# A change to a kernel

A Trainium2 kernel in raw Bass. Each change is traced through the code before it is run; then its result is given, and at the end why.

## The inputs

From the reference program:

~~~python
D_MODEL = 1024
BATCH = 1
SEQ = 256
DEPTH = 1
CHUNK = 64
EXPAND = 2
E_A = EXPAND * D_MODEL // 2
E_B = EXPAND * D_MODEL // 2
A_GROUPS = 8
A_BLOCK = 128
B_GROUPS = 8
CONV_WIDTH = 31
PLE_DIM = 256
NORM_EPS = 1e-6
LN_EPS = 1e-5
N_IN = 3 * E_A + 3 * E_B + 2 * D_MODEL
SPLIT_IDX = [E_A, 2 * E_A, 3 * E_A, 3 * E_A + E_B, 3 * E_A + 2 * E_B,
             3 * E_A + 3 * E_B, 3 * E_A + 3 * E_B + D_MODEL]
HEAD_DIM = 64
N_HEADS_A = 8
N_HEADS_B = 8
D_A = N_HEADS_A * HEAD_DIM
D_B = N_HEADS_B * HEAD_DIM
N_IDX_HEADS = 8
IDX_DIM = 64
D_RNN = 512
N_RNN_BLOCKS = 8
RNN_BLOCK = D_RNN // N_RNN_BLOCKS
CONV_WIDTH_2 = 4
LRU_C = 8.0
D_FF = 4 * D_MODEL
MOBA_BLOCK = 256
MOBA_TOPK = 3
DSA_MAX_TOPK = 256
Q_BLOCK = 128
N_BUCKETS = 32
MAX_DISTANCE = 128
N_BRANCHES = 3
N_ATTN_HEADS = N_HEADS_A + N_HEADS_B
EPS = 1e-6
NEG = -1e30
D_IN = sum(IN_SPLITS)
IN_OFFSETS = tuple(int(o) for o in np.cumsum(IN_SPLITS)[:-1])
_drawn_inputs = setup_inputs
def setup_inputs(seed=0):
    out = dict(first_inputs(seed))
    for name, value in second_inputs(seed + 1).items():
        if name != "x":
            out[name + "_2"] = value
    return out
def setup_inputs(seed=0):
    import zlib
    import numpy as np
    out = dict(_drawn_inputs(seed))
    spreads = {}
    factors = {'b_in': 3.315,
     'a_ln_g': 3.936,
     'a_ln_b': 6.404,
     'b_conv_b': 4.24,
     'b_gn_g': 3.392,
     'b_gn_b': 6.577,
     'ple_norm_g': 9.977,
     'b_r_2': 8.0,
     'b_i_2': 7.289,
     'a_bs': 2.895}
    for name, (base, spread) in spreads.items():
        noise = np.random.default_rng([zlib.crc32(name.encode()), seed]).standard_normal(out[name].shape)
        drawn = base * np.exp(spread * noise) if base else spread * noise
        out[name] = __import__('jax').numpy.asarray(drawn.astype(out[name].dtype))
    for name, factor in factors.items():
        out[name] = (out[name] * factor).astype(out[name].dtype)
    return out
~~~

## The kernel

This version passes the check below. Parts that the changes do not touch are left out, as marked.

~~~python
import numpy as np
import concourse.bass as bass
from concourse import mybir
from contextlib import ExitStack
F32 = mybir.dt.float32
F32R = mybir.dt.float32r
ALU = mybir.AluOpType
ACT = mybir.ActivationFunctionType
P = 128
S = 256
D = 1024
KD = D // P
NR = S // P
# ... lines 14 to 16 left out
DH = 64
HEADS = 8
# ... lines 19 to 28 left out
UW = 2048
SLOTS = 3
LRU_C = 8.0
C_BIN, C_NORM, C_CONVB, C_GNG, C_GNB, C_PLE, C_FIN, C_MIX = 0, 64, 72, 80, 88, 96, 104, 112
# ... lines 33 to 46 left out
FIRST = {}
for _c, (_kind, _j) in enumerate(UNITS):
    if _j == 0:
        FIRST[_kind] = _c
# ... lines 51 to 55 left out
POOL_WORDS = 1024
# ... lines 57 to 78 left out
def block_program(nc, I, onehot, causal, scratch, out):
    ctx = ExitStack()
    with ctx:
# ... lines 82 to 90 left out
        b_hi, b_lo = sb("b_hi", [P, KD, S], F32R), sb("b_lo", [P, KD, S], F32R)
        c_hi, c_lo = sb("c_hi", [P, NT, S], F32R), sb("c_lo", [P, NT, S], F32R)
        xT = sb("xT", [P, KD, S])
        abc = sb("abc", [P, 3 * UW])
        x_rows = abc[:, 0:UW].rearrange("p (r n) -> p r n", r=NR)
        v_rows = x_rows
        mix = abc[:, 0:UW].rearrange("p (t s) -> p t s", t=KD)
        gate_a = mix
        xn = abc[:, UW:2 * UW].rearrange("p (t s) -> p t s", t=KD)
        u_act = abc[:, UW:2 * UW].rearrange("p (t s) -> p t s", t=KD)
        gate_b = u_act
        conv = abc[:, 2 * UW:3 * UW].rearrange("p (t s) -> p t s", t=KD)
        sq1 = conv
        gates2 = abc[:, :].rearrange("p (t s) -> p t s", t=3 * KD)
        xcc = abc[:, 0:1024].rearrange("p (t s) -> p t s", t=NT)
        lru_r = abc[:, 1024:2048].rearrange("p (t s) -> p t s", t=NT)
        lru_i = abc[:, 2048:3072].rearrange("p (t s) -> p t s", t=NT)
        lru_a = abc[:, 3072:4096].rearrange("p (t s) -> p t s", t=NT)
# ... lines 109 to 114 stand in the diff
        qi = reg_d[:, 0:1024].rearrange("p (t s) -> p t s", t=NT)
        ki = reg_d[:, 1024:1280]
        score = reg_d[:, 1280:1664]
        keep = reg_d[:, 1664:2048]
        z = [reg_d[:, 0:384], reg_d[:, 384:768]]
        reg_e = sb("reg_e", [P, UW])
# ... lines 121 to 125 left out
        relb_sb = reg_e[0:32, 1792:1808]
        heads_sb = reg_e[0:32, 1808:1808 + P]
        qa = reg_e[:, 0:1024].rearrange("p (t s) -> p t s", t=NT)
        ka = reg_e[:, 1024:2048].rearrange("p (t s) -> p t s", t=NT)
# ... lines 130 to 137 stand in the diff
        kb = reg_f[:, 1024:2048].rearrange("p (t s) -> p t s", t=NT)
        relu_t = [reg_f[:, 0:384], reg_f[:, 384:768]]
        reg_w = sb("reg_w", [P, UW])
# ... lines 141 to 145 left out
        fin_bc = reg_w[:, 0:1024]
# ... lines 147 to 157 left out
        ones_r = ones[:, :].bitcast(F32R)
# ... lines 159 to 170 left out
        r_col = sb("r_col", [P, NR])
        wi = sb("wi", [P, NR, HEADS])
        top8 = sb("top8", [P, NR, HEADS])
        ssq = sb("ssq", [P, NR])
        rinv = sb("rinv", [P, NR])
        rstd = sb("rstd", [P, NR])
        diag = tmp[:, 1, 0:S].rearrange("p (r n) -> p r n", r=NR)
        table_probe = sb("table_probe", [1, 1])
        bn = sb("bn", [P, NR, 4, 6])
        mv = sb("mv", [P, NR, 2])
# ... lines 181 to 186 stand in the diff
        rr = sb("rr", [P, 16, NR])
        sums = ctx.enter_context(nc.psum_tensor("sums", [P, 4, 512], F32))
        U = [sums[:, i, :] for i in range(SLOTS)]
        M = [ctx.enter_context(nc.psum_tensor(f"misc{i}", [P, 512], F32)) for i in range(4)] + [sums[:, 3, :]]
        names = """loaded0 loaded1 loaded2 wiT_ready wi_T wi_ready x_loaded0 x_loaded1 vec_loaded vec2_loaded early_loaded
            late_loaded consts hi_ready lo_ready multiplied act_drained dve_drained vchain achain
# ... lines 193 to 196 left out
            ya_lo yb_hi yb_lo mg_hi mg_lo x1_hi x1_lo sq_ready ms_ready r1_std gate_sig x2_ready
            b2_hi b2_lo sq12 ms2_ready s2_std s3_pre s3_std rb_ready rcol_T rcol_ready gfree dots
            relu_done sc_step bias_rows_T rv_ready heads_ready sq_summed y_mm pool_lo_ready scratch_stored
# ... lines 200 to 207 stand in the diff
        bias_reloaded = [sems["bias_reloaded0"], sems["bias_reloaded1"]]
        Sm = sems
        block = ctx.enter_context(nc.Block())
        def unit_words(c):
            kind = UNITS[c][0]
            return {"ple": 1024, "ple2": 1024}.get(kind, UW)
        def ring_view(ring, c):
            kind = UNITS[c][0]
            if kind == "ki":
                return ring[:, c % SLOTS, :].rearrange("p (k n) -> p k n", k=KD)[:, :, 0:DH + HEADS]
            return ring[:, c % SLOTS, 0:unit_words(c)]
        off1 = {"u": 0, "v": 1024, "za": 2048, "ab": 3072, "ag": 4096, "zb": 5120, "ga": 6144, "gb": 7168}
        off2 = {"qa": 0, "ka": 512, "va": 1024, "qb": 1536, "kb": 2048, "vb": 2560, "qi": 3072, "ki": 3584,
                "wi": 3648, "xc": 3656, "yc": 4168, "g2": 4680}
# ... lines 222 to 266 left out
        def _(sy):
# ... lines 268 to 270 left out
            def load(c):
                if c >= SLOTS:
                    sy.wait_ge(Sm["lo_ready"], lo_count(c - SLOTS))
                    if shared(c - SLOTS):
                        sy.wait_ge(Sm["pool_lo_ready"], pool_count(c - SLOTS))
# ... lines 276 to 283 left out
                sy.dma_start(dst, unit_source(c)).then_inc(loaded[c % SLOTS], 16)
            for c in range(LOOP0):
# ... lines 286 to 290 left out
                if c == 1:
                    sy.dma_start(ws_rows, I["a_ws"][0].rearrange("g i j -> i g j")).then_inc(Sm["early_loaded"], 16)
                    sy.dma_start(bs_bc, I["a_bs"][0].partition_broadcast(P)).then_inc(Sm["early_loaded"], 16)
                    sy.dma_start(bias_v, I["b_in"][:, 1024:2048]).then_inc(Sm["early_loaded"], 16)
                    sy.dma_start(p_rows, I["p"][0, 0].rearrange("(r p) k -> p r k", p=P)
                                 ).then_inc(Sm["early_loaded"], 16)
                if c == FIRST["pb"] + 1:
                    sy.wait_ge(Sm["yb_ready"], 4)
                    sy.dma_start(causal_sb, causal).then_inc(Sm["late_loaded"], 16)
                    sy.dma_start(onehot_sb, onehot).then_inc(Sm["late_loaded"], 16)
                    sy.dma_start(relb_sb, I["rel_bias_2"]).then_inc(Sm["late_loaded"], 16)
                    sy.wait_ge(Sm["gfree"], 1)
# ... lines 303 to 307 left out
                if c == FIRST["wo"]:
                    sy.wait_ge(Sm["pv_mm"], 2 * HEADS)
                    sy.dma_start(fin_bc, I["final_norm_g_2"].partition_broadcast(P)).then_inc(Sm["late_loaded"], 16)
                if c == FIRST["gate"]:
                    sy.wait_ge(Sm["rv_ready"], 2)
                    sy.dma_start(scratch, rv_sb.rearrange("p (a u) -> p a u", a=1).to_broadcast([P, P // COPIES, BW])
                                 ).then_inc(Sm["scratch_stored"], 16)
                    sy.wait_ge(Sm["scratch_stored"], 16)
                if c == FIRST["gate"] + 1:
                    load_bias(sy, 0)
                    load_bias(sy, 1)
            with sy.Fori(0, LOOP_PAIRS // PAIRS_A_TURN) as i:
                for q in range(PAIRS_A_TURN):
                    for half in range(2):
                        c = LOOP0 + 2 * q + half
                        sy.wait_ge(Sm["lo_ready"], 6 * i + lo_count(c - SLOTS))
                        if half == 0:
# ... lines 325 to 329 left out
                        sy.dma_start(dst, src).then_inc(loaded[c % SLOTS], 16)
            c = LOOP0 + 2 * LOOP_PAIRS
            sy.wait_ge(Sm["lo_ready"], lo_count(c - SLOTS))
# ... lines 333 to 339 stand in the diff
        @block.gpsimd
        def _(gp):
            for t, val in ((ident, 0.0), (ones, 1.0), (o128, 1.0 / P), (o1024, 1.0 / D)):
                gp.memset(t[:, :], val).then_inc(Sm["consts"], 1)
            gp.memset(sel_var[:, :, :], 0.0).then_inc(Sm["consts"], 1)
            gp.memset(sel_bc[:, :, :], 0.0).then_inc(Sm["consts"], 1)
            gp.wait_ge(Sm["consts"], 6)
            gp.affine_select(out=ident[:, :], in_=ident[:, :], compare_op=ALU.not_equal, fill=1.0, base=0,
                             pattern=[[-1, P]], channel_multiplier=1).then_inc(Sm["consts"], 1)
            gp.affine_select(out=sel_var[:, :, :], in_=sel_var[:, :, :], compare_op=ALU.not_equal, fill=1.0 / P,
                             base=0, pattern=[[1, NT], [-1, NT]], channel_multiplier=0).then_inc(Sm["consts"], 1)
# ... lines 351 to 356 stand in the diff
                    gp.memset(w_gates, 0.0).then_inc(Sm["gfree"], 1)
                if shared(c):
                    gp.wait_ge(Sm["hi_ready"], c + 1)
                    for w0 in (0, POOL_WORDS) if pool_alone(c) else (POOL_WORDS,):
                        cols = slice(w0, w0 + POOL_WORDS)
                        gp.tensor_tensor(wlo[:, c % SLOTS, cols], raw[:, c % SLOTS, cols],
                                         whi[:, c % SLOTS, cols].bitcast(F32), ALU.subtract
                                         ).then_inc(Sm["pool_lo_ready"], 1)
                if FIRST["out"] + 2 < c <= FIRST["out"] + 5:
                    n = c - FIRST["out"] - 2
                    gp.wait_ge(Sm["sq_ready"], n + 1)
                    if n > 1:
                        gp.wait_ge(Sm["sq_summed"], n - 1)
                    gp.tensor_tensor(sq1[:, 0:2, :], sq1[:, 0:2, :], sq1[:, 2 * n:2 * n + 2, :], ALU.add
# ... lines 371 to 374 left out
                if kind == "ag":
                    gp.wait_ge(Sm["act_drained"], c - 1)
# ... lines 377 to 381 left out
                elif kind == "za":
                    gp.wait_ge(Sm["act_drained"], c - 1)
                    gp.tensor_tensor(u_act[:, 2 * j:2 * j + 2, :], u_act[:, 2 * j:2 * j + 2, :],
                                     tmp[:, (8 + j) % 3, :].rearrange("p (t s) -> p t s", t=2), ALU.mult
                                     ).then_inc(Sm["u_gated"], 1)
            for n in range(1, 4):
                gp.wait_ge(Sm["sq1_done"], n + 1)
                if n > 1:
                    gp.wait_ge(Sm["sq1_summed"], n - 1)
                gp.tensor_tensor(sq1[:, 0:2, :], sq1[:, 0:2, :], sq1[:, 2 * n:2 * n + 2, :], ALU.add
                                 ).then_inc(Sm["sq1_summed"], 1)
                gp.wait_ge(Sm["sq2_done"], n + 1)
                if n > 1:
                    gp.wait_ge(Sm["sq2_summed"], n - 1)
                gp.tensor_tensor(sq2[:, 0:2, :], sq2[:, 0:2, :], sq2[:, 2 * n:2 * n + 2, :], ALU.add
                                 ).then_inc(Sm["sq2_summed"], 1)
            gp.wait_ge(Sm["km_ready"], 2)
            for h in range(HEADS):
                wait_bias(gp, h // 2)
                if h >= 2:
                    gp.wait_ge(Sm["z_ready"], h - 1)
                bt = bias_t[:, (h // 2) % 2, h % 2, :]
                gp.tensor_tensor(bkm[h % 2][:, 0:S], bt, keep[:, 0:S], ALU.add).then_inc(Sm["bkm_ready"], 1)
                gp.tensor_tensor(bkm[h % 2][:, S:S + P], bt[:, P:S], keep[:, S:S + P], ALU.add
                                 ).then_inc(Sm["bkm_ready"], 1)
                if h % 2:
                    pair = h // 2 + 2
                    gp.wait_ge(Sm["bkm_ready"], 2 * (h + 1))
                    load_bias(gp, pair)
            for pair in range(6, 8):
                gp.wait_ge(Sm["z_ready"], 2 * (pair - 1))
                load_bias(gp, pair)
        @block.scalar
        def _(act):
            chain = [0]
            def link(ins):
                chain[0] += 1
                ins.then_inc(Sm["achain"], 1)
                act.wait_ge(Sm["achain"], chain[0])
# ... lines 421 to 427 left out
            for r in range(NR):
                act.wait_ge(Sm[f"x_loaded{r}"], 16)
                act.activation(abc[:, 2 * UW + D * r:2 * UW + D * (r + 1)], x_rows[:, r, :], ACT.Square,
                               accum_out=ssq[:, r:r + 1]).then_inc(Sm["ssq_ready"], 1)
            act.wait_ge(Sm["rinv_ready"], 1)
            act.activation(rstd[:, :], rinv[:, :], ACT.Sqrt).then_inc(Sm["rstd_ready"], 1)
            hi(0)
            for k in range(KD):
                act.wait_ge(Sm["xn_ready"], k + 1)
                act.activation(a_hi[:, k, :], xn[:, k, :], ACT.Copy).then_inc(Sm["in_hi"], 1)
            hi(1)
            def drain_tiles(c, dst, func, col):
                act.wait_ge(Sm["multiplied"], c + 1)
                for n in range(2):
                    ins = act.activation(dst(n), U[c % SLOTS][:, S * n:S * n + S], func,
                                         bias=vec[:, col + n:col + n + 1])
# ... lines 444 to 447 left out
            def take_tmp():
# ... lines 449 to 452 left out
                elif n >= 11:
                    act.wait_ge(Sm["u_gated"], n - 10)
                return n % 3
            def gn_square(b):
                act.wait_ge(Sm["d_ready"], 2 * (b + 1))
                act.activation(gn_sq, conv[:, 4 * b:4 * b + 4, :], ACT.Square).then_inc(Sm["gsq_ready"], 1)
            def gn_std(b):
                act.wait_ge(Sm["gvar_ready"], b + 1)
                act.activation(gs, M[2][0:NT, 0:S], ACT.Sqrt, bias=LN_EPS).then_inc(Sm["gstd_ready"], 1)
            def gn_silu(b):
                act.wait_ge(Sm["hn_ready"], 2 * (b + 1))
                for t in range(4 * b, 4 * b + 4):
                    act.activation(conv[:, t, :], conv[:, t, :], ACT.Silu, bias=vec[:, C_GNB + t:C_GNB + t + 1],
                                   scale=vec[:, C_GNG + t:C_GNG + t + 1]).then_inc(Sm["silu_ready"], 1)
            for c in range(1, FIRST["pa"] + 1):
# ... lines 468 to 497 left out
                if c == 2:
                    act.wait_ge(Sm["pT_ready"], 1)
                    act.activation(c_hi[:, 0:2, :], M[4][:, :].rearrange("p (k s) -> p k s", k=2), ACT.Copy
# ... lines 501 to 506 stand in the diff
                        act.wait_ge(Sm["wsT_ready"], h + 1)
                        ins = act.activation(wsT[:, 4 * h:4 * h + 4, :],
                                             M[h][:, :].rearrange("p (g i) -> p g i", g=4), ACT.Copy)
                        ins.then_inc(Sm["wsT_sb"], 1)
                if c == FIRST["u"] + 1:
                    act.wait_ge(Sm["vvar_ready"], 1)
                    act.activation(rstd[:, :], rinv[:, :], ACT.Sqrt).then_inc(Sm["vstd_ready"], 1)
                if kind == "zb":
                    act.wait_ge(Sm["y_a"], j + 1)
                    act.activation(b_hi[:, 2 * j:2 * j + 2, :], mix[:, 2 * j:2 * j + 2, :], ACT.Copy
# ... lines 517 to 536 left out
            for j in range(4):
                hi(FIRST["pb"] + 2 + j)
                act.wait_ge(Sm["mg_added"], j + 1)
# ... lines 540 to 542 left out
            act.wait_ge(Sm["lam_abs"], 1)
            act.activation(sp[:, 1, :], sp[:, 0, :], ACT.Exp, scale=-1.0).then_inc(Sm["lam_exp"], 1)
# ... lines 545 to 556 left out
            act.activation(r3_bc[:, :], M[4][:, 0:S], ACT.Sqrt, bias=EPS).then_inc(Sm["r1_std"], 1)
# ... lines 558 to 561 left out
            for j in range(4):
# ... lines 563 to 569 left out
                act.activation(sq1[:, 2 * j:2 * j + 2, :], xT[:, 2 * j:2 * j + 2, :], ACT.Square
                               ).then_inc(Sm["sq1_done"], 1)
                for k in (2 * j, 2 * j + 1):
                    ins = act.activation(sq2[:, k, :], xT[:, k, :], ACT.Square, scale=vec[:, C_FIN + k:C_FIN + k + 1])
                ins.then_inc(Sm["sq2_done"], 1)
# ... lines 575 to 583 left out
            def exps(h):
                act.wait_ge(Sm["z_ready"], h + 1)
                for r, cols in ((1, slice(0, S)), (0, slice(S, S + P))):
                    act.activation(z[h % 2][:, cols], z[h % 2][:, cols], ACT.Exp, bias=nmx[:, h, r:r + 1],
                                   accum_out=rs[:, h, r:r + 1]).then_inc(Sm["exp_done"], 1)
# ... lines 589 to 597 left out
            for c in range(FIRST["qi"] + 1, FIRST["pc2"] + 1):
# ... lines 599 to 607 left out
                if c == LRU_AT + 1:
                    for t in range(NT):
                        act.wait_ge(Sm["ri_ready"], t + 1)
                        act.activation(lru_r[:, t, :], M[t][:, 0:S], ACT.Sigmoid, bias=vec2[:, D_BR + t:D_BR + t + 1])
                        act.activation(lru_i[:, t, :], M[t][:, S:2 * S], ACT.Sigmoid,
                                       bias=vec2[:, D_BI + t:D_BI + t + 1]).then_inc(Sm["ri_act"], 1)
# ... lines 614 to 645 left out
            for j in range(6):
                if j < 4:
                    hi(FIRST["pc2"] + 3 + j)
                if j >= 4:
                    for half in range(2):
                        n = 2 * (j - 4) + half
                        act.wait_ge(Sm["mg_added"], 4 + n + 1)
                        act.activation(b_hi[:, 2 * n:2 * n + 2, :], merged[:, 2 * n:2 * n + 2, :], ACT.Copy,
                                       scale=0.5).then_inc(Sm["m2_hi"], 1)
# ... lines 655 to 677 left out
            def hi_at(slot, count_loaded, count_mult):
                act.wait_ge(loaded[slot], count_loaded)
                act.wait_ge(Sm["multiplied"], count_mult)
                act.activation(whi[:, slot, :], raw[:, slot, :], ACT.Copy).then_inc(Sm["hi_ready"], 1)
            def loop_body(i, last=False):
                for q in range(PAIRS_A_TURN):
                    for half in range(2):
                        c = LOOP0 + 2 * q + half
                        n = c + 2
                        if not (last and n > LOOP0 + 6):
                            hi_at(n % SLOTS, 32 * i + 16 * (n // SLOTS + 1), 6 * i + (n - SLOTS + 1))
                        if half == 1:
                            act.wait_ge(Sm["multiplied"], 6 * i + c)
                            act.wait_ge(Sm["h_lo"], 3 * i + q + 1)
                            act.activation(tmp[:, 0, :].rearrange("p (t s) -> p t s", t=2), sums[:, 2:4, S:2 * S],
                                           ACT.Copy).then_inc(Sm["act_drained"], 1)
                            act.wait_ge(Sm["sq_up"], 3 * i + q + 2)
                            b = 2 * ((q + 1) % 3)
                            act.activation(b_hi[:, b:b + 2, :], tmp[:, 1, :].rearrange("p (t s) -> p t s", t=2),
                                           ACT.Copy).then_inc(Sm["h_hi"], 1)
            with act.Fori(0, LOOP_PAIRS // PAIRS_A_TURN - 1) as i:
                loop_body(i)
# ... lines 700 to 710 stand in the diff
            def link(ins):
                chain[0] += 1
                ins.then_inc(Sm["vchain"], 1)
                ve.wait_ge(Sm["vchain"], chain[0])
            def col(t, n):
                return t[:, n:n + 1]
            def lo(c):
# ... lines 718 to 720 left out
                dst, src, part = ring_view(wlo, c), ring_view(raw, c), ring_view(whi, c)
                if shared(c):
                    dst, src, part = (ap[:, 0:UW - POOL_WORDS] for ap in (dst, src, part))
                ve.tensor_tensor(dst, src, part.bitcast(F32), ALU.subtract).then_inc(Sm["lo_ready"], 1)
            def split_lo(dst, src, part, done):
                ve.tensor_tensor(dst, src, part.bitcast(F32), ALU.subtract).then_inc(Sm[done], 1)
# ... lines 727 to 760 left out
            def conv_taps(n):
                for _ in range(n):
# ... lines 763 to 773 left out
                    if k == 0:
                        ve.wait_ge(Sm["h_ready"], pair + 2)
                        ve.tensor_scalar(dst, h_pad[:, t, 0:S], col(w_conv, t), col(vec, C_CONVB + t),
                                         ALU.mult, ALU.add).then_inc(Sm["tap"], 1)
                    else:
                        ve.scalar_tensor_tensor(dst, h_pad[:, t, k:k + S], col(w_conv, k * KD + t), acc,
                                                ALU.mult, ALU.add).then_inc(Sm["tap"], 1)
# ... lines 781 to 871 left out
                ve.tensor_tensor(dst, two(U[c % SLOTS][:, :]), by, ALU.mult).then_inc(Sm["dve_drained"], 1)
# ... lines 873 to 900 left out
                ve.tensor_tensor(tiles, tiles, two(tmp[:, j % 3, :]), ALU.add).then_inc(Sm["mg_added"], 1)
# ... lines 902 to 908 left out
            ve.scalar_tensor_tensor(sp[:, 0, :], lam, -1.0, lam, ALU.mult, ALU.max).then_inc(Sm["lam_abs"], 1)
# ... lines 910 to 925 left out
                ve.tensor_scalar(sp[:, 7, :], sp[:, 6, :], -LRU_C, None, ALU.mult).then_inc(Sm["lam_ready"], 1)
# ... lines 927 to 933 left out
                ve.tensor_tensor(tiles, tiles, two(U[c % SLOTS][:, :]), ALU.add).then_inc(Sm["dve_drained"], 1)
# ... lines 935 to 959 left out
            for j in range(4):
# ... lines 961 to 973 left out
                ve.tensor_tensor(tiles, tiles, two(tmp[:, j % 3, :]), ALU.add).then_inc(Sm["x2_ready"], 1)
# ... lines 975 to 978 left out
            ve.tensor_tensor(r8_bc[:, :], M[0][:, 0:S], r8_bc[:, :], ALU.add).then_inc(Sm["s3_pre"], 1)
# ... lines 980 to 985 left out
            def score_step(h):
                ve.wait_ge(Sm["relu_done"], h + 1)
                for r, cols in ((1, slice(0, S)), (0, slice(S, S + P))):
# ... lines 989 to 992 left out
                    else:
                        ve.wait_ge(Sm["sc_step"], 2 * h - (r == 1))
                        ve.scalar_tensor_tensor(score[:, cols], relu_t[h % 2][:, cols], wi[:, r, h:h + 1],
                                                score[:, cols], ALU.mult, ALU.add).then_inc(Sm["sc_step"], 1)
            topk = [0]
            def top_rounds(n):
                for _ in range(n):
# ... lines 1000 to 1002 left out
                    for r, v in views:
                        ve.wait_ge(Sm["km_step"], 4 * i - (r == 1)) if i else ve.wait_ge(Sm["sc_step"], 18)
                        ve.max(top8[:, r, :], v).then_inc(Sm["km_step"], 1)
                    for r, v in views:
                        ve.wait_ge(Sm["km_step"], 4 * i + 2 - (r == 1))
                        ve.match_replace(v, top8[:, r, :], v, TAKEN).then_inc(Sm["km_step"], 1)
            def logits(h):
# ... lines 1010 to 1020 left out
                for r, cols, b in ((1, slice(0, S), b1), (0, slice(S, S + P), b0)):
                    ve.tensor_tensor_reduce(out=z[h % 2][:, cols], in0=M[h % 2][:, cols], in1=b, scale=1.0,
                                            scalar=-3.4e38, op0=ALU.add, op1=ALU.max, accum_out=mx[:, h, r:r + 1]
                                            ).then_inc(Sm["mx_ready"], 1)
                ve.wait_ge(Sm["mx_ready"], 2 * (h + 1))
                ve.tensor_scalar(nmx[:, h, :], mx[:, h, :], -1.0, None, ALU.mult).then_inc(Sm["z_ready"], 1)
            def normalise(h):
                ve.wait_ge(Sm["exp_done"], 2 * (h + 1))
                link(ve.reciprocal(rr[:, h, :], rs[:, h, :]))
                for r, cols in ((1, slice(0, S)), (0, slice(S, S + P))):
                    ve.tensor_scalar(z[h % 2][:, cols], z[h % 2][:, cols], rr[:, h, r:r + 1], None, ALU.mult
# ... lines 1032 to 1035 left out
            for c in range(FIRST["qi"] + 1, FIRST["pc2"] + 1):
                kind, j = UNITS[c - 1]
                lo(c + 2)
                d = c - 1
# ... lines 1040 to 1057 stand in the diff
                    drain(d, xc[:, 2 * j:2 * j + 2, TAPS2 - 1:TAPS2 - 1 + S], bc)
                elif kind == "yc":
                    drain(d, two(tmp[:, j, :]), bc)
                elif kind in ("kb", "ka", "qb", "qa"):
                    dst = {"kb": kb, "ka": ka, "qb": qb, "qa": qa}[kind]
                    if kind == "qa" and j == 0:
# ... lines 1064 to 1066 left out
                elif kind in ("vb", "va"):
                    dst = vb if kind == "vb" else va
                    ve.wait_ge(Sm["multiplied"], d + 1)
                    for r in range(NR):
                        ins = ve.tensor_scalar(dst[:, r, S * j:S * j + S], U[d % SLOTS][:, S * r:S * r + S],
                                               r_col[:, r:r + 1], None, ALU.mult)
# ... lines 1073 to 1079 left out
                if kind == "qi" and j == 1:
                    ve.wait_ge(Sm["s2_std"], 1)
                    link(ve.reciprocal(r2_bc[:, :], r2_bc[:, :]))
                    for k in range(KD):
                        ve.scalar_tensor_tensor(xT[:, k, :], xT[:, k, :], col(vec, C_FIN + k), r2_bc[:, :],
                                                ALU.mult, ALU.mult).then_inc(Sm["x3_ready"], 1)
# ... lines 1086 to 1088 left out
                if c == IDX_AT + 4:
                    for r, cols in ((1, slice(0, S)), (0, slice(S, S + P))):
                        ve.wait_ge(Sm["sc_step"], 16)
                        ve.wait_ge(Sm["late_loaded"], 16 * 7)
                        ve.scalar_tensor_tensor(score[:, cols], score[:, cols], IDX_SCALE, causal_sb[:, cols],
                                                ALU.mult, ALU.add).then_inc(Sm["sc_step"], 1)
                if kind == "xc" and j == 1:
                    ve.wait_ge(Sm["xcc_ready"], 1)
                    ve.wait_ge(Sm["dve_drained"], drained_count(d))
                    for k in range(TAPS2):
                        for t in range(NT):
# ... lines 1100 to 1103 left out
                            else:
                                ve.wait_ge(Sm["xcc_ready"], NT * (k - 1) + t + 2)
                                ve.scalar_tensor_tensor(xcc[:, t, :], xc[:, t, k:k + S],
                                                        col(vec2, D_CW2 + NT * k + t), xcc[:, t, :], ALU.mult,
                                                        ALU.add).then_inc(Sm["xcc_ready"], 1)
                if TOP_AT <= c < TOP_AT + 4:
                    top_rounds(KEEP // 8 // 4)
                if c == TOP_AT + 4:
                    ve.wait_ge(Sm["km_step"], 4 * (KEEP // 8))
# ... lines 1113 to 1145 left out
            for n in range(6):
# ... lines 1147 to 1162 left out
                if kind != "pc2":
                    for half in range(2):
                        t = 4 * j + 2 * half
                        tiles = merged[:, t:t + 2, :]
                        if half == 0:
                            ve.wait_ge(Sm["vchain"], chain[0])
# ... lines 1169 to 1173 left out
                        else:
                            ins.then_inc(Sm["mg_added"], 1)
                    if kind == "pa2":
                        for half in range(2):
                            t = 4 * j + 2 * half
                            ve.wait_ge(Sm["m2_hi"], 2 * j + half + 1)
# ... lines 1180 to 1182 left out
                else:
                    ve.wait_ge(Sm["vchain"], chain[0])
                    ve.wait_ge(Sm["dve_drained"], drained_count(c))
                lo(c + 3)
            for j in range(4):
# ... lines 1188 to 1190 left out
                if j == 0:
                    ve.wait_ge(Sm["x3_ready"], KD)
                ve.tensor_tensor(tiles, tiles, two(U[c % SLOTS][:, :]), ALU.add).then_inc(Sm["dve_drained"], 1)
# ... lines 1194 to 1204 left out
            ve.reciprocal(rr[:, 0, :], rinv[:, :]).then_inc(Sm["r4_ready"], 1)
# ... lines 1206 to 1213 left out
            def relu_squares(drained, summed, count, slot):
                ve.wait_ge(Sm["act_drained"], drained)
                ve.tensor_tensor(two(tmp[:, 0, :]), sums[:, 2:4, 0:S], two(tmp[:, 0, :]), ALU.add
                                 ).then_inc(Sm["up_summed"], 1)
                ve.wait_ge(Sm["up_summed"], summed)
# ... lines 1219 to 1221 left out
            def loop_body(i, last=False):
                for q in range(PAIRS_A_TURN):
                    for half in range(2):
                        c = LOOP0 + 2 * q + half
                        if half == 1:
                            relu_squares(3 * i + (act0 + q + 1), 3 * i + (q + 1), 3 * i + (q + 2), (q + 1) % 3)
                        n = c + 2
                        if not (last and n > LOOP0 + 6):
# ... lines 1230 to 1232 left out
                                             ).then_inc(Sm["lo_ready"], 1)
            with ve.Fori(0, LOOP_PAIRS // PAIRS_A_TURN - 1) as i:
                loop_body(i)
# ... lines 1236 to 1261 stand in the diff
                return pe.transpose(dst, src[:, r, P * k:P * k + P], ident[:, :])
            def begin(c):
                pe.wait_ge(Sm["lo_ready"], lo_count(c))
# ... lines 1265 to 1295 left out
            def arriving(units, h, l, arrive, early=6, between=None):
                def tile_products(c, k):
                    hs, ls = slot3w(whi, c % SLOTS, KD), slot3w(wlo, c % SLOTS, KD)
                    for n in range(2):
                        dst, cols = U[c % SLOTS][:, S * n:S * n + S], slice(P * n, P * n + P)
# ... lines 1301 to 1319 left out
            def arrival(hi_done, lo_done, tiles_each=1, before=0):
                def arrive(k, part):
                    pe.wait_ge(Sm[lo_done if part else hi_done], before + k // tiles_each + 1)
                return arrive
            def rows_out(c, h, l, bias=None):
                begin(c)
# ... lines 1326 to 1333 stand in the diff
            def vectors_T(tile, n, at):
                pe.transpose(M[4][:, at:at + n], vec_rows[0:n, tile, :], ident[0:n, 0:n]).then_inc(Sm["vecs_T"], 1)
            for r in range(NR):
# ... lines 1337 to 1351 left out
            def conv_mean(b):
                pe.wait_ge(Sm["tap"], TAPS * NT * (b + 1))
                if b == 0:
                    pe.wait_ge(Sm["mix_ready"], KD)
# ... lines 1356 to 1375 left out
            for c in range(FIRST["pa"]):
                kind, j = UNITS[c]
                if kind == "v":
                    if j == 0:
                        pe.wait_ge(Sm["bv_lo"], 1)
# ... lines 1381 to 1498 left out
            def values(t):
                v, head = (vb, 2 * t) if t < PAIRS // 2 else (va, 2 * t - HEADS)
                cols = [slice(DH * (head + n), DH * (head + n) + DH) for n in range(2)]
# ... lines 1502 to 1507 left out
                for n, q in enumerate(halves):
                    pe.matmul(M[4][q, a + P:a + S], v[:, 1, cols[n]], pT[n][:, S:S + P], start=False, stop=True
# ... lines 1510 to 1519 left out
            for c in range(FIRST["ki"], FIRST["pc2"]):
                kind, j = UNITS[c]
                if kind in ("vb", "va"):
                    rows_out(c, b_hi, b_lo)
                elif kind == "ki":
                    begin(c)
                    product(U[c % SLOTS][0:DH + HEADS, 0:S], weights(c % SLOTS, KD, 0, DH + HEADS), tiles(b_hi, b_lo), KD
# ... lines 1527 to 1533 stand in the diff
                        ins = pe.matmul(M[3][:, r:r + 1], r_bc[0:1, P * r:P * r + P], ones[0:1, 0:1], start=True,
                                        stop=True)
# ... lines 1536 to 1542 stand in the diff
                    ins.then_inc(Sm["wi_T"], 1)
                if IDX_AT <= c < IDX_AT + 4:
                    if c == IDX_AT + 1:
                        pe.wait_ge(Sm["wi_ready"], NR)
                    if c == IDX_AT:
                        pe.wait_ge(Sm["dve_drained"], drained_count(FIRST["ki"]))
                    dots(c - IDX_AT)
                if c == LRU_AT:
                    pe.wait_ge(Sm["relu_done"], HEADS)
# ... lines 1552 to 1599 left out
            def down_block(slot, h0, first, last):
                wh = whi[:, slot, :].rearrange("p (k n) -> p k n", k=2)
                wl = wlo[:, slot, :].rearrange("p (k n) -> p k n", k=2)
                for r in range(NR):
                    rows = slice(P * r, P * r + P)
                    for half in range(2):
                        cols = slice(512 * half, 512 * half + 512)
                        dst = M[2 * r + half][:, :]
                        for k in range(2):
                            hh, hl = b_hi[:, h0 + k, rows], b_lo[:, h0 + k, rows]
                            pe.matmul(dst, hh, wh[:, k, cols], start=first and k == 0, stop=False,
                                      skip_group_check=True)
# ... lines 1612 to 1619 stand in the diff
            def pairs(i, first=False):
                for q in range(PAIRS_A_TURN):
                    c = LOOP0 + 2 * q
                    pe.wait_ge(Sm["lo_ready"], 6 * i + lo_count(c))
                    if not (first and q == 0):
                        pe.wait_ge(Sm["up_summed"], 3 * i + q)
# ... lines 1626 to 1649 left out
    row, key = np.arange(P)[:, None], np.arange(S)[None, :]
    one = np.where(key <= P + row, 0.0, NEG)
# ... lines 1652 to 1667 left out
~~~

## The check

Each version is built for the chip and then run in the instruction-level simulator with its race detector on. The run must end, and the outputs must be finite and agree with the reference within bounds. A version can fail by a data race, a semaphore race, a deadlock, NaN or inf, wrong values, a read of memory that it has not written, or a refusal by the build. The simulator fills memory that was never written with NaN and refuses most reads of bytes that still belong to an earlier tile.

## Change 1, to the kernel above

~~~diff
--- before.py
+++ after.py
@@ -109,6 +109,7 @@
         lru_b = abc[:, 4096:5120].rearrange("p (t s) -> p t s", t=NT)
         y_rows = abc[:, 0:UW].rearrange("p (r n) -> p r n", r=NR)
         y_sq = abc[:, UW:UW + D]
+        y_g = abc[:, 2 * UW:2 * UW + D].rearrange("p (r n) -> p r n", r=NR)
         reg_d = sb("reg_d", [P, KD * (S + PAD)])
         h_pad = reg_d[:, :].rearrange("p (t s) -> p t s", t=KD)
         sq2 = reg_d[:, 0:UW].rearrange("p (t s) -> p t s", t=KD)
@@ -130,8 +131,8 @@
         x4_rows = reg_e[:, :].rearrange("p (r n) -> p r n", r=NR)
         reg_f = sb("reg_f", [P, UW])
         bias_v = reg_f[0:1, 0:1024]
-        bias_hi = b_hi[0:1, 0:4, :].rearrange("p t s -> p (t s)")
-        bias_lo = b_lo[0:1, 0:4, :].rearrange("p t s -> p (t s)")
+        bias_rows = b_hi[:, 0:4, :].rearrange("p t s -> p (t s)")
+        bias_hi, bias_lo = bias_rows[0:1, :], bias_rows[32:33, :]
         p_rows = reg_f[:, 1024:1536].rearrange("p (r k) -> p r k", r=NR)
         merged = reg_f[:, :].rearrange("p (t s) -> p t s", t=KD)
         qb = reg_f[:, 0:1024].rearrange("p (t s) -> p t s", t=NT)
@@ -181,6 +182,7 @@
         gs, gr = r2_bc[0:NT, :], r8_bc[0:NT, :]
         wiT = r3_bc[DH:DH + HEADS, :]
         sp = sb("sp", [P, 8, NT])
+        fin_sq = sp[:, 0, :]
         mx = sb("mx", [P, 16, NR])
         nmx = sb("nmx", [P, 16, NR])
         rs = sb("rs", [P, 16, NR])
@@ -200,8 +202,8 @@
             bias_loaded0 bias_loaded1 xcc_ready ri_ready ri_act lru_act lru_dve yc_act g_act
             km_ready bkm_ready s_mm z_ready exp_done p_ready t_mm pT_copied pv_mm o_hi o_lo yc_hi
             yc_lo m2_hi m2_lo x4_hi x4_lo x4T x4_copied r4_ssq r4_ready sq_up h_hi h_lo fin_y
-            fin_ssq fin_inv fin_std fin_out stored bias_reloaded0 bias_reloaded1 mg_added km_step
-            mx_ready up_summed x3_ready u_gated bv_hi bv_lo mix_ready sq1_done sq2_done sq1_summed sq2_summed s2_ready r2_done lam_abs lam_exp lam_ready""".split()
+            fin_ssq fin_inv fin_std fin_out fin_act fin_g stored bias_reloaded0 bias_reloaded1 mg_added km_step
+            mx_ready up_summed x3_ready u_gated bv_zero bv_hi bv_lo mix_ready sq1_done sq2_done sq1_summed sq2_summed s2_ready r2_done lam_abs lam_exp lam_ready""".split()
         sems = {n: sem(n) for n in names}
         loaded = [sems["loaded0"], sems["loaded1"], sems["loaded2"]]
         bias_loaded = [sems["bias_loaded0"], sems["bias_loaded1"]]
@@ -333,7 +335,7 @@
             sy.dma_start(slot3(raw, c % SLOTS, 2), w_down[:, FF // S - 1, :, :]).then_inc(loaded[c % SLOTS], 16)
             for n in range(2 * NR):
                 r, cols = n // 2, slice(512 * (n % 2), 512 * (n % 2) + 512)
-                sy.wait_ge(Sm["fin_out"], n + 1)
+                sy.wait_ge(Sm["fin_act" if n % 2 else "fin_out"], r + 1)
                 sy.dma_start(out[0].rearrange("(r p) d -> r p d", p=P)[r][:, cols], y_rows[:, r, cols]
                              ).then_inc(Sm["stored"], 16)
             sy.wait_ge(Sm["stored"], 16 * 2 * NR)
@@ -351,6 +353,7 @@
             gp.affine_select(out=sel_bc[:, :, :], in_=sel_bc[:, :, :], compare_op=ALU.not_equal, fill=1.0, base=0,
                              pattern=[[-1, NT], [0, P]], channel_multiplier=1).then_inc(Sm["consts"], 1)
             gp.memset(h_pad[:, :, 0:PAD], 0.0).then_inc(Sm["h_ready"], 1)
+            gp.memset(bias_rows.bitcast(F32), 0.0).then_inc(Sm["bv_zero"], 1)
             for c in range(FIRST["gate"] + 1):
                 if c == FIRST["pa"] + 4:
                     gp.wait_ge(Sm["yb_ready"], 4)
@@ -501,6 +504,7 @@
                                    ).then_inc(Sm["pT_hi"], 1)
                 if c == 4:
                     act.wait_ge(Sm["early_loaded"], 64)
+                    act.wait_ge(Sm["bv_zero"], 1)
                     act.activation(bias_hi, bias_v, ACT.Copy).then_inc(Sm["bv_hi"], 1)
                 if c == 7:
                     for h in range(2):
@@ -700,11 +704,17 @@
             loop_body(LOOP_PAIRS // PAIRS_A_TURN - 1, last=True)
             act.activation(table_probe[:, :], ones[0:1, 0:1], ACT.Sqrt)
             for r in range(NR):
-                act.wait_ge(Sm["fin_y"], r + 1)
-                act.activation(y_sq, y_rows[:, r, :], ACT.Square, accum_out=ssq[:, r:r + 1]
-                               ).then_inc(Sm["fin_ssq"], 1)
+                for half in range(2):
+                    n = 2 * r + half
+                    act.wait_ge(Sm["fin_y"], n + 1)
+                    act.activation(y_sq[:, 512 * half:512 * half + 512], y_rows[:, r, 512 * half:512 * half + 512],
+                                   ACT.Square, accum_out=fin_sq[:, n:n + 1]).then_inc(Sm["fin_ssq"], 1)
                 act.wait_ge(Sm["fin_inv"], r + 1)
                 act.activation(rstd[:, r:r + 1], rinv[:, r:r + 1], ACT.Sqrt).then_inc(Sm["fin_std"], 1)
+                act.wait_ge(Sm["fin_std"], r + 1)
+                act.wait_ge(Sm["fin_g"], r + 1)
+                act.activation(y_rows[:, r, 512:1024], y_g[:, r, :], ACT.Copy, scale=rstd[:, r:r + 1]
+                               ).then_inc(Sm["fin_act"], 1)
         @block.vector
         def _(ve):
             chain = [0]
@@ -1040,18 +1050,18 @@
                 if kind == "qi":
                     drain(d, qi[:, 2 * j:2 * j + 2, :], bc)
                 elif kind == "ki":
-                    ve.wait_ge(Sm["rcol_T"], 1)
-                    ve.tensor_copy(r_col[:, :], M[3][:, 0:NR]).then_inc(Sm["rcol_ready"], 1)
-                    ve.wait_ge(Sm["rcol_ready"], 1)
                     ve.wait_ge(Sm["multiplied"], d + 1)
                     for half in range(2):
                         ve.tensor_tensor(ki[DH * half:DH * half + DH, :], U[d % SLOTS][0:DH, 0:S], r_bc[0:DH, :],
-                                         ALU.mult).then_inc(Sm["rcol_ready"], 1)
+                                         ALU.mult)
                     ve.tensor_copy(wiT, U[d % SLOTS][DH:DH + HEADS, 0:S]).then_inc(Sm["dve_drained"], 1)
                 elif kind == "xc":
                     if j == 0:
                         ve.memset(xc[:, :, 0:TAPS2 - 1], 0.0).then_inc(Sm["xcc_ready"], 1)
+                        ve.wait_ge(Sm["rcol_T"], 1)
                         ve.wait_ge(Sm["wi_T"], 1)
+                        ve.tensor_copy(r_col[:, :], M[3][:, 0:NR]).then_inc(Sm["rcol_ready"], 1)
+                        ve.wait_ge(Sm["rcol_ready"], 1)
                         for r in range(NR):
                             ve.tensor_scalar(wi[:, r, :], M[3][:, HEADS * (r + 1):HEADS * (r + 2)], r_col[:, r:r + 1],
                                              None, ALU.mult).then_inc(Sm["wi_ready"], 1)
@@ -1236,26 +1246,24 @@
             loop_body(LOOP_PAIRS // PAIRS_A_TURN - 1, last=True)
             ve.wait_ge(Sm["r4_ready"], 1)
             ve.wait_ge(Sm["x4_copied"], 4)
-            for r in range(NR):
-                ve.wait_ge(Sm["y_mm"], r + 1)
-                for half in range(2):
-                    cols = slice(512 * half, 512 * half + 512)
-                    ins = ve.scalar_tensor_tensor(y_rows[:, r, cols], M[2 * r + half][:, :], rr[:, 0, r:r + 1],
-                                                  x4_rows[:, r, cols], ALU.mult, ALU.add)
-                    if half == 0:
-                        chain[0] += 1
-                        ins.then_inc(Sm["vchain"], 1)
-                ins.then_inc(Sm["fin_y"], 1)
             ve.wait_ge(Sm["late_loaded"], 16 * 8)
             for r in range(NR):
-                ve.wait_ge(Sm["fin_ssq"], r + 1)
+                for half in range(2):
+                    n, cols = 2 * r + half, slice(512 * half, 512 * half + 512)
+                    ve.wait_ge(Sm["y_mm"], n + 1)
+                    ve.scalar_tensor_tensor(y_rows[:, r, cols], M[n][:, :], rr[:, 0, r:r + 1],
+                                            x4_rows[:, r, cols], ALU.mult, ALU.add).then_inc(Sm["fin_y"], 1)
+                ve.wait_ge(Sm["fin_y"], 2 * r + 2)
+                ve.tensor_tensor(y_g[:, r, :], y_rows[:, r, 512:1024], fin_bc[:, 512:1024], ALU.mult
+                                 ).then_inc(Sm["fin_g"], 1)
+                ve.wait_ge(Sm["fin_ssq"], 2 * r + 2)
+                link(ve.tensor_tensor(ssq[:, r:r + 1], fin_sq[:, 2 * r:2 * r + 1], fin_sq[:, 2 * r + 1:2 * r + 2],
+                                      ALU.add))
                 link(ve.tensor_scalar(rinv[:, r:r + 1], ssq[:, r:r + 1], 1.0 / D, EPS, ALU.mult, ALU.add))
                 ve.reciprocal(rinv[:, r:r + 1], rinv[:, r:r + 1]).then_inc(Sm["fin_inv"], 1)
                 ve.wait_ge(Sm["fin_std"], r + 1)
-                for half in range(2):
-                    cols = slice(512 * half, 512 * half + 512)
-                    ve.scalar_tensor_tensor(y_rows[:, r, cols], y_rows[:, r, cols], rstd[:, r:r + 1],
-                                            fin_bc[:, cols], ALU.mult, ALU.mult).then_inc(Sm["fin_out"], 1)
+                ve.scalar_tensor_tensor(y_rows[:, r, 0:512], y_rows[:, r, 0:512], rstd[:, r:r + 1],
+                                        fin_bc[:, 0:512], ALU.mult, ALU.mult).then_inc(Sm["fin_out"], 1)
         @block.tensor
         def _(pe):
             def rows_T(src, k, r, dst):
@@ -1326,8 +1334,7 @@
                 for r in range(NR):
                     dst = U[c % SLOTS][:, S * r:S * r + S]
                     if bias is not None:
-                        for n, part in enumerate((bias_hi, bias_lo)):
-                            pe.matmul(dst, ones_r[0:1, :], part[:, bias], start=n == 0, stop=False)
+                        pe.matmul(dst, ones_r, bias_rows[:, bias], start=True, stop=False)
                     ins = product(dst, row_tiles(h, l, r), weights(c % SLOTS, KD, 0, S), KD, first=bias is None)
                 ins.then_inc(Sm["multiplied"], 1)
             pe.wait_ge(Sm["consts"], 9)
@@ -1527,7 +1534,7 @@
                             ).then_inc(Sm["multiplied"], 1)
                 else:
                     columns(c, b_hi, b_lo)
-                if c == FIRST["ki"]:
+                if c == FIRST["ki"] + 1:
                     pe.wait_ge(Sm["rb_ready"], 1)
                     pe.wait_ge(Sm["x2_ready"], 4)
                     for r in range(NR):
@@ -1536,7 +1543,6 @@
                     ins.then_inc(Sm["rcol_T"], 1)
                 if c == FIRST["ki"] + 1:
                     pe.wait_ge(Sm["dve_drained"], drained_count(FIRST["ki"]))
-                    pe.wait_ge(Sm["rcol_ready"], 1)
                     for r in range(NR):
                         ins = pe.transpose(M[3][:, HEADS * (r + 1):HEADS * (r + 2)], wiT[:, P * r:P * r + P],
                                            ident[DH:DH + HEADS, DH:DH + HEADS])
@@ -1612,8 +1618,8 @@
                             pe.matmul(dst, hl, wh[:, k, cols], start=False, stop=False, skip_group_check=True)
                             ins = pe.matmul(dst, hh, wl[:, k, cols], start=False, stop=last and k == 1,
                                             skip_group_check=True)
-                    if last:
-                        ins.then_inc(Sm["y_mm"], 1)
+                        if last:
+                            ins.then_inc(Sm["y_mm"], 1)
                 if not last:
                     ins.then_inc(Sm["multiplied"], 1)
             arriving([UP0], a_hi, a_lo, arrival("x4_hi", "x4_lo"), between=residual_T)
~~~

### Trace

**Step 1. Hunks in order.**
- `y_g`: a view of `abc[:, 4096:5120]` as [P, 2, 512].
- `bias_rows = b_hi[:, 0:4, :]`, with `bias_hi` on row 0 and `bias_lo` on row 32. `bias_lo` leaves `b_lo`.
- `fin_sq = sp[:, 0, :]`.
- New semaphores `fin_act`, `fin_g`, `bv_zero`.
- Sync: odd stores wait on `fin_act`, even ones on `fin_out`.
- Pool: a memset of `bias_rows` increments `bv_zero`. Scalar waits for it before writing `bias_hi`.
- Scalar tail: half-row squares into `fin_sq`, and a scaled Copy of `y_g`.
- Vector `ki`/`xc`: the `r_col` copy moves from `ki` to `xc` j=0, and two increments of `rcol_ready` go.
- Vector tail: rewritten per half, with `y_g`.
- Tensor: one K=128 bias matmul; the `r_col` matmuls move to `FIRST["ki"] + 1`; the `rcol_ready` wait is removed; `y_mm` is incremented per half.

**Step 2. Bias arithmetic.** `pe.matmul(dst, ones_r, bias_rows[:, bias], start=True, stop=False)` contracts 128 rows. Stationary is [128,128] of ones and moving is [128,256]. Row 0 gives hi, row 32 gives lo, and the other 126 rows must be finite zeros. `gp.memset(bias_rows.bitcast(F32), 0.0)` covers all 128 partitions and 4·256 = 1024 words. The sum is hi + lo, as the two K=1 matmuls gave. All rows of `ones` are 1.0 and the tensor engine waits `consts` ≥ 9.

**Step 3. Can the memset erase a bias row?** Row 0: scalar waits `bv_zero` ≥ 1 before its Copy. Row 32: vector writes through `split_lo(dst, src, part, done)`, whose call is left out. It reads `bias_hi`, so it must follow `bv_hi`, which follows `bv_zero`. Tensor waits `bv_lo` ≥ 1 at `v` j=0, so the chain memset, hi, lo, matmul holds.

**Step 4. Operands of that split.** Inputs `bias_v` and `bias_hi` both start at partition 0; the output starts at partition 32, a quadrant start. Two inputs in one quadrant meet the rule in the Trainium skill's VectorE page. An output in another quadrant also occurs with `ki[DH * half:...]`, written at 64 from `U[...][0:DH]`.

**Step 5. Can other data in `b_hi` collide, now that 128 rows are read?** The printed early writer is `zb`, `act.activation(b_hi[:, 2 * j:2 * j + 2, :], mix...)`, behind `y_a`. It writes partition 0 as well as the rest, so the ordering needed for the old `bias_hi` row covers every row. `y_a` needs the mixed `v` values, hence finished `v` matmuls.

**Step 6. `r_col` on the tensor side.** At c = ki+1 tensor waits `rb_ready` and `x2_ready`, writes `M[3]` columns 0 and 1, then waits for the `ki` drain. It next transposes `wiT` into columns 8:16 and 16:24. Does removing the `rcol_ready` wait put a vector read of bank `M[3]` beside these writes? Vector now waits `rcol_T` ≥ 1 and `wi_T` ≥ 1 before `tensor_copy(r_col, M[3][:, 0:NR])`, so both writes precede the read. A transpose clearing bits does not alter columns 0:2, as only bits are cleared.

**Step 7. Later reuse of `M[3]`.** `dots` at `IDX_AT + 1` waits `wi_ready` ≥ NR = 2, and both increments follow the `r_col` copy in vector order with a wait on `rcol_ready` ≥ 1. `dots(0)` has no such wait, and its banks are left out; the same exposure already applied to the `wi` reads of `M[3]`. The new copy adds a read just before them, after the same `wi_T`.

**Step 8. Users of `r_col`.** `wi` reads it after `rcol_ready` ≥ 1. `vb` and `va` read it as a scalar. If either unit came before `xc` j=0 it would read unwritten bytes. `UNITS` is left out. The transposes sit at ki+1 and `wi_T` is consumed at `xc` j=0, which suggests `xc` directly follows `ki`, but no printed line proves it.

**Step 9. Lost waits in `ki`.** The removed `rcol_T` wait implied `rb_ready`. `r_bc` is now read with only `multiplied` in front. The two `qi` units were drained earlier with `bc`; `drain` and the definition of `bc` are left out, but they would need the same row scale ready. The two `ki` writes lose their increments, while the following `tensor_copy` increments `dve_drained`. The skill's ScalarE/VectorE queues are strict FIFO, and the `vb` loop likewise signals only its last instruction. `rcol_ready` now ends at 1 rather than 3; no printed wait asks for more than 1.

**Step 10. Circular wait at ki+1?** Vector drains `ki` without needing `rcol_T`; tensor then passes `dve_drained`, signals `rcol_T` and `wi_T`; vector proceeds in `xc`. No cycle.

**Step 11. `y_mm`.** `if last:` now sits inside `for half`, outside `for k`. Increments arrive after `M[0]`, `M[1]`, `M[2]`, `M[3]`, giving 1, 2, 3, 4. Vector waits n+1 before `M[n]`. While it reads `M[0]`, tensor writes `M[1]`, a different bank.

**Step 12. Tail, r=0.** Vector raises `fin_y` to 1, 2. It waits 2, writes `y_g[:,0,:]`, and sets `fin_g`=1. Scalar squares halves into `fin_sq` columns 0 and 1, with `fin_ssq`=2. Vector adds them under `link`, computes `rinv` under `link`, takes the reciprocal, and sets `fin_inv`=1. Scalar takes the root and sets `fin_std`=1. It waits for it, since a scalar operand may otherwise be stale, waits `fin_g`, and writes the upper half. Vector writes the lower half after `fin_std` ≥ 1.

**Step 13. Tail, r=1.** Thresholds are `y_mm` 3, 4; `fin_y` 3, 4; `fin_ssq` 4; `fin_g`, `fin_inv`, `fin_std` 2. All match. Stores n=0..3 wait `fin_out` 1, `fin_act` 1, `fin_out` 2, `fin_act` 2, each on the engine that wrote those columns. The removed manual `vchain` increment took its `chain[0] += 1` with it, so later `link` counts agree.

**Step 14. Overwrites in the tail.** Scalar overwrites `y_rows[:, r, 512:1024]`. Vector's read of it ended at `fin_g`; scalar's own square ended before `fin_ssq`, which `fin_inv` implies. Vector overwrites 0:512 after `fin_ssq` ≥ 2r+2. `y_sq` is 2048:3072 and `y_g` 4096:5120, both inside 6144 and disjoint. Earlier uses of `conv` and `gates2` there precede the feed-forward. `sp[:, 0, :]` belonged to the finished lambda chain, and needs four columns: NT is 4 by `xcc` (1024/256).

**Step 15. Values and legality.** (y·g)·rstd equals (y·rstd)·g up to rounding. ACTIVATE takes scale as a per-partition pointer; with Copy the skill mentions special operand handling without forbidding it. `late_loaded` ≥ 128 still precedes every `fin_bc` read. Three more semaphores and no new SBUF are small growth.

**Step 16. Weighing.** No printed fault stands. The riskiest new access is the moved read of `M[3]` into `r_col`, closed by `ve.wait_ge(Sm["wi_T"], 1)` before it and `wi_ready` after it. Remaining risk lies in the hidden `UNITS` order and hidden waits on `rcol_ready`. The forecast is a pass.

Verdict before the run: it passes the check (chance of passing: 85 in 100).

### Result

The version failed with a data race.

~~~text
PsumBankConflict: PSUM bank conflict (core 0): PE WRITE(misc3) and the earlier PE WRITE(misc3) both use PSUM bank 7, partitions 0-31, and nothing orders them: the earlier instruction is PE instruction #2613 and engine PE is only synchronized with PE instructions through #2563. PSUM collision: two Tensor Engine matmuls from different row tiles (stationary operands at SBUF partitions 0 and 64, tiling mode 32x128) write the same PSUM bank quadrant (partitions 0-127 and 0-127) without ordering. The PE array runs different row tiles of one tiling mode concurrently; on trn2 this is NRT error 1004 (PSUM_COLLISION) at 4 or more fp32 columns per matmul and silently wrong sums at 1-2 columns.
Prior Instruction I-5997 :  PE Matmult out=[dt.float32@misc3_set+1:[[512, 128], [1, 1]]] in=[dt.float32@s_ones_set:[[128, 1], [1, 1]], dt.float32@s_r_bc_set+128:[[256, 1], [1, 128]]] start_tensor_calc=True stop_tensor_calc=True tile_size=(32, 128) tile_position=(0, 0)  update:S[rcol_T]++1
Current Instruction I-5999 :  PE Matmult wait:S[dve_drained]>=19 out=[dt.float32@misc3_set+8:[[512, 128], [1, 8]]] in=[dt.float32@s_ident_set+8256:[[128, 8], [1, 8]], dt.float32@s_r3_bc_set+16384:[[256, 8], [1, 128]]] start_tensor_calc=True stop_tensor_calc=True is_transpose=True tile_size=(32, 128) tile_position=(64, 0) 
~~~

## Why change 1 failed

Another version passed the same check. Against the failing version:

~~~diff
--- before.py
+++ after.py
@@ -1063,7 +1063,7 @@
                         ve.tensor_copy(r_col[:, :], M[3][:, 0:NR]).then_inc(Sm["rcol_ready"], 1)
                         ve.wait_ge(Sm["rcol_ready"], 1)
                         for r in range(NR):
-                            ve.tensor_scalar(wi[:, r, :], M[3][:, HEADS * (r + 1):HEADS * (r + 2)], r_col[:, r:r + 1],
+                            ve.tensor_scalar(wi[:, r, :], M[2][:, HEADS * r:HEADS * (r + 1)], r_col[:, r:r + 1],
                                              None, ALU.mult).then_inc(Sm["wi_ready"], 1)
                     drain(d, xc[:, 2 * j:2 * j + 2, TAPS2 - 1:TAPS2 - 1 + S], bc)
                 elif kind == "yc":
@@ -1544,7 +1544,7 @@
                 if c == FIRST["ki"] + 1:
                     pe.wait_ge(Sm["dve_drained"], drained_count(FIRST["ki"]))
                     for r in range(NR):
-                        ins = pe.transpose(M[3][:, HEADS * (r + 1):HEADS * (r + 2)], wiT[:, P * r:P * r + P],
+                        ins = pe.transpose(M[2][:, HEADS * r:HEADS * (r + 1)], wiT[:, P * r:P * r + P],
                                            ident[DH:DH + HEADS, DH:DH + HEADS])
                     ins.then_inc(Sm["wi_T"], 1)
                 if IDX_AT <= c < IDX_AT + 4:
~~~

At `c == FIRST["ki"] + 1` the tensor engine writes bank `M[3]` from two row tiles. The last `r_col` matmul (I-5997) has stationary `r_bc[0:1, ...]`, row tile 0, and output column 1. The first `wiT` transpose (I-5999) reads `wiT = r3_bc[DH:DH + HEADS, :]` at partition 64, row tile 64, and writes columns 8 to 15, since `HEADS * (r + 1)` is 8 at r=0. Both cover all 128 partitions, hence the same bank and quadrants.

Between them stands only the `dve_drained` wait for the `ki` drain. That drain no longer waits for `rcol_T`, so it can be met before I-5997 ends. The removed `pe.wait_ge(Sm["rcol_ready"], 1)` had closed the loop: vector waited `rcol_T`, copied `r_col`, then signalled.

The message states the rule: different row tiles of one tiling mode writing one bank quadrant need ordering. The Trainium skill's PSUM page agrees, with in-order matmuls no exemption across row tiles. Moving the transposes, and the `wi` reads, to `M[2]` puts them in another bank, which cures this pair.

A chip is exposed too: both sources give error 1004 at 4 or more columns and silently wrong sums at 1 or 2. Here one write has 1 column and the other 8; that mixture is not run.

The trace in hindsight. Step 6 is where it went wrong. It noted the removed wait, then asked only whether a vector read of `M[3]` could meet the writes, and closed with "A transpose clearing bits does not alter columns 0:2". It assumed that two writes of the tensor engine need nothing between them. The operands were printed: `r_bc[0:1, P * r:P * r + P]` starts at partition 0, `wiT` at `DH`, 64, and both outputs are in `M[3]`. Step 10 even recorded that vector drains `ki` "without needing `rcol_T`", the fact that leaves the pair unordered, but used it only against a cycle. It also put the `rcol_T` signal after the `dve_drained` wait, while the printed code signals `rcol_T` on the last `r_col` matmul, before that wait. Step 16 then named the `M[3]` read as the riskiest access and passed over the writes.

Step 7 closed on "the same exposure already applied", which is no proof. Step 9 leaned on FIFO for the two `ki` writes that lost their increments. The passing version keeps both, and no printed line shows a fault there.

When a wait between two tensor instructions is removed, or a matmul is moved beside another, compare the start partitions of their operands: if the row tiles differ in one tiling mode and the outputs share a PSUM bank and quadrant, find the wait or explicit drain that orders the writes, since queue order does not suffice.
